# A change to a kernel

A Trainium2 kernel in Tile for eight cores. Each change is traced through the code before it is run; then its result is given, and at the end why.

## The inputs

From the reference program:

~~~python
D_MODEL = 1024
BATCH = 1
SEQ = 512
DEPTH = 2
GRID_W = 64
CTX_LEN = 256
N_EVEN = (DEPTH + 1) // 2
N_ODD = DEPTH // 2
H_A = 4
DK_A = 128
DV_A = 128
H_B = 4
DK_B = 64
DV_B = 128
CONV_W = 3
CHUNK = 32
MIX_W = H_A * DV_A + H_B * DV_B
N_HEADS_C = 8
N_KV_C = 2
GROUP_C = N_HEADS_C // N_KV_C
HEAD_DIM = 128
AXIS_DIM = HEAD_DIM // 2
Q_BLOCK = 128
ROPE_THETA = 10000.0
D_QKV_C = (N_HEADS_C + 2 * N_KV_C) * HEAD_DIM
D_FF = ((8 * D_MODEL // 3 + 255) // 256) * 256
AB_SPLIT = (H_A * DK_A, H_A * DV_A, H_A * DV_A, H_A * DK_A, H_A * DK_A,
            2 * H_B * DK_B, H_B * DV_B, H_B * DV_B, 4 * H_B)
D_AB_IN = sum(AB_SPLIT)
kernel_name = "hybrid_hgrn2_mlstm_gqa_prefix_dit"
_drawn_inputs = setup_float32
def setup_float32(seed: int = 0) -> dict:
    key = jax.random.key(0)
    ks = jax.random.split(key, 20)
    f32 = jnp.float32
    def nrm(k, shape, s):
        return jax.random.normal(k, shape, f32) * s
    ig_b = nrm(ks[11], (N_EVEN, 2, H_B), 0.01)
    fg_b = jnp.linspace(3.0, 6.0, H_B, dtype=f32) + nrm(ks[12], (N_EVEN, 2, H_B), 0.01)
    return {
        "x": nrm(ks[0], (BATCH, SEQ, D_MODEL), 1.0),
        "c": nrm(ks[1], (BATCH, D_MODEL), 1.0),
        "ctx": nrm(ks[2], (BATCH, CTX_LEN, D_MODEL), 1.0),
        "c_ctx": nrm(ks[3], (D_MODEL,), 1.0),
        "ada_w": nrm(ks[4], (DEPTH, D_MODEL, 6 * D_MODEL), 0.5 * D_MODEL ** -0.5),
        "ada_b": nrm(ks[5], (DEPTH, 6 * D_MODEL), 0.02),
        "norm_g": 1.0 + nrm(ks[6], (DEPTH, 4, D_MODEL), 0.02),
        "ffn_w_in": nrm(ks[7], (DEPTH, D_MODEL, 2 * D_FF), D_MODEL ** -0.5),
        "ffn_w_out": nrm(ks[8], (DEPTH, D_FF, D_MODEL), D_FF ** -0.5),
        "ab_w_in": nrm(ks[9], (N_EVEN, D_MODEL, D_AB_IN), D_MODEL ** -0.5),
        "ab_conv": nrm(ks[10], (N_EVEN, CONV_W, 2 * H_B * DK_B), CONV_W ** -0.5),
        "ab_gate_b": jnp.stack([ig_b, fg_b], axis=2).reshape(N_EVEN, 4, H_B),
        "hgrn_lb": nrm(ks[13], (2, DEPTH + 1, H_A * DK_A), 0.1),
        "ab_out_g": 1.0 + nrm(ks[14], (N_EVEN, MIX_W), 0.02),
        "ab_w_out": nrm(ks[15], (N_EVEN, MIX_W, D_MODEL), MIX_W ** -0.5),
        "attn_w_qkv": nrm(ks[16], (N_ODD, D_MODEL, D_QKV_C), D_MODEL ** -0.5),
        "attn_qk_g": 1.0 + nrm(ks[17], (N_ODD, 2, HEAD_DIM), 0.02),
        "attn_w_out": nrm(ks[18], (N_ODD, N_HEADS_C * HEAD_DIM, D_MODEL), (N_HEADS_C * HEAD_DIM) ** -0.5),
    }
def setup_float32(seed=0):
    import zlib
    import numpy as np
    out = dict(_drawn_inputs(seed))
    spreads = {}
    factors = {'norm_g': 2.846, 'hgrn_lb': 5.124, 'ab_out_g': 8.0, 'attn_qk_g': 8.0}
    for name, (base, spread) in spreads.items():
        noise = np.random.default_rng([zlib.crc32(name.encode()), seed]).standard_normal(out[name].shape)
        drawn = base * np.exp(spread * noise) if base else spread * noise
        out[name] = __import__('jax').numpy.asarray(drawn.astype(out[name].dtype))
    for name, factor in factors.items():
        out[name] = (out[name] * factor).astype(out[name].dtype)
    return out
def setup_inputs():
    return {k: jnp.asarray(v).astype(jnp.bfloat16) for k, v in setup_float32(0).items()}
~~~

## The kernel

This version passes the check below. Parts that the changes do not touch are left out, as marked.

~~~python
import numpy as np
import ml_dtypes
import concourse.bass as bass
from concourse import mybir
AF = mybir.ActivationFunctionType
OP = mybir.AluOpType
AX = mybir.AxisListType
BF = mybir.dt.bfloat16
H = mybir.dt.float16
F32 = mybir.dt.float32
RG = [list(range(8))]
EPS = 1e-6
NCTX, NLAT, NT = 256, 512, 768
SEGS = [(256, 512), (0, 256)]
# ... lines 15 to 17 left out
def _consts():
    p = np.arange(128)
    ident = np.eye(128)
# ... lines 21 to 38 left out
def kernel(tc, ins, outs):
# ... lines 40 to 57 left out
    xT = cp.tile([128, 8, 96], H, name="xT")
# ... lines 59 to 61 left out
    smT = cp.tile([128, 80], F32, name="smT")
    ropeT = cp.tile([128, 2, 64], H, name="ropeT")
    w_about = wp0.tile([128, 8, 1024], BF, name="w_about")
    w_in0 = wp0.tile([128, 8, 2, 352], BF, name="w_in0", tag="w_in")
    w_out0 = wp0.tile([128, 8, 3, 1024], BF, name="w_out0", tag="w_out")
    ident = None
# ... lines 68 to 90 left out
    ident = cb[:, 0:128]
# ... lines 92 to 95 left out
    drf = cp.tile([128, 1], F32, name="drf")
    ndrf = cp.tile([128, 1], F32, name="ndrf")
# ... lines 98 to 118 left out
    def after(late, early):
        tc.add_manual_dep(late.ins, early.ins.name, SYNC, reason="hold the bulk load back")
    NOSYNC = mybir.DependencyInfo(mybir.DependencyClass.NoSync, mybir.DependencyReason.DATA)
    def order(late, early):
        tc.add_manual_dep(late.ins, early.ins.name, NOSYNC, reason="issue order")
    class Chain:
        def __init__(self, depth, gate=None):
            self.q, self.depth, self.gate = [], depth, gate
        def __call__(self, out, in_):
            d = nc.sync.dma_start(out=out, in_=in_)
            if len(self.q) >= self.depth:
                after(d, self.q[-self.depth])
            elif self.gate is not None:
                after(d, self.gate)
            self.q.append(d)
            return d
# ... lines 135 to 141 left out
        for R in range(8):
# ... lines 143 to 145 left out
    def load_w(ch, dst, src, pieces):
        n = src.shape[0] // 128
        st = n // pieces
        for i in range(pieces):
            ch(dst[:, i * st:(i + 1) * st, :],
               src[i * st * 128:(i + 1) * st * 128, :].rearrange("(k p) n -> p k n", p=128))
    ps = open_pool(tc.psum_pool(name="ps", bufs=6))
    def mm_ps(name, shape=(128, 512), dt=F32):
        return ps.tile(list(shape), dt, name=name, tag="mm")
    def hg_ps(name, shape=(128, 512), dt=F32):
        return ps.tile(list(shape), dt, name=name, tag="hg", bufs=2)
# ... lines 157 to 187 left out
    adaB = sp1.tile([128, 10240], BF, name="adaB")
# ... lines 189 to 219 left out
    csil = sc.tile([128, 2], H, name="csil")
    nc.vector.tensor_mul(csil[:], c2[:], ce[:])
    def ada_mm(pt, wt, nt, t0=0):
        for t in range(t0, nt):
            nc.tensor.matmul(pt[:, t, :], lhsT=wt[:, t * 128:t * 128 + 128], rhs=csil[:], start=True, stop=True)
# ... lines 225 to 229 left out
    with tc.collective(replica_groups=RG, shared_outs=[m0r[:]], sems=1) as cc:
        cc.remote_dma_broadcast_einops(m0r[:], a0s[:], remote_sem=cc.sems[0], repeat="R p f -> S p R f")
        cc.wait_inc(cc.sems[0], 16, acquire=[m0r[:]])
# ... lines 233 to 251 left out
    for i in range(6):
# ... lines 253 to 265 left out
        for j in range(4):
# ... lines 267 to 270 left out
            if i % 2 == 1:
                v = 0 if i < 4 else 1
                for f in (2 * j, 2 * j + 1):
                    dst = hT[:, f, col - 128:col + 128]
                    if f % 2 == 0:
                        nc.vector.tensor_scalar(dst, pxs[j][:, 0, :], A0[:, f, v:v + 1], sc_v[:, f, v:v + 1], OP.mult, OP.add)
                    else:
                        nc.scalar.activation(dst, pxs[j][:, 1, :], AF.Identity, scale=A0[:, f, v:v + 1], bias=sc_v[:, f, v:v + 1])
    lastmm = [None]
    def proj_fm(widx):
        tiles = []
        for (c0, n) in SEGS:
            pt = mm_ps("pj")
            for k in range(8):
                lastmm[0] = nc.tensor.matmul(pt[:, 0:n], lhsT=wqz[:, k, widx, :], rhs=hT[:, k, c0:c0 + n], start=(k == 0), stop=(k == 7))
            tiles.append((pt, c0, n))
        return tiles
    NTB = [128, NT]
    qa = sc.tile(NTB, H, name="qa")
    sg = sc.tile(NTB, F32, name="sg")
    gate = sc.tile(NTB, F32, name="gate")
    gpre = sc.tile(NTB, F32, name="gpre")
    qkx = sc.tile(NTB, F32, name="qkx")
    qkh = sc.tile(NTB, H, name="qkh")
    qk = sc.tile(NTB, H, name="qk")
    kb = sc.tile([64, NT], H, name="kb")
# ... lines 297 to 300 left out
    m1r = sc.tile([128, 8, 160], F32, name="m1r")
    grecv = cp.tile([128, 8, 96], H, name="grecv")
# ... lines 303 to 305 left out
    sc2 = s2.__enter__()
    coll = tc.collective(replica_groups=RG, shared_outs=[m1r[:], grecv[:], orecv[0][:], orecv[1][:]], sems=4)
    cc = coll.__enter__()
    def slots(buf3):
        return (buf3[:, :, 0:32], buf3[:, ::-1, 32:64], buf3[:, :, 64:80], buf3[:, ::-1, 80:96])
    def sigmoid_(t):
        nc.scalar.activation(t, t, AF.Exp, scale=-1.0)
        nc.scalar.activation(t, t, AF.Ln, bias=1.0)
        nc.scalar.activation(t, t, AF.Exp, scale=-1.0)
    zclamp = []
    for pt, c0, n in proj_fm(1):
        zclamp.append(nc.vector.tensor_scalar(sg[:, c0:c0 + n], pt[:, 0:n], -80.0, None, OP.max))
        sigmoid_(sg[:, c0:c0 + n])
# ... lines 319 to 324 left out
    psm2 = hg_ps("psm2", (128, 6), BF)
    nc.tensor.transpose(psm2[:], sm2[:], idb[0:6, 0:6])
    first = nc.vector.tensor_copy(smT[:, 74:80], psm2[:])
    after(first, zclamp[-1])
    nc.vector.tensor_reduce(lbm[:], smT[:, 74:77], AX.X, OP.max)
    nc.vector.tensor_scalar(lbe[:], smT[:, 74:77], lbm[:], None, OP.subtract)
    nc.scalar.activation(lbe[:], lbe[:], AF.Exp)
    nc.vector.tensor_reduce(lbs[:], lbe[:], AX.X, OP.add)
    nc.vector.reciprocal(lbs[:], lbs[:])
    nc.vector.tensor_mul(lb[:], lbe[:, 0:1], lbs[:])
    nc.vector.tensor_scalar(olb[:], lb[:], -1.0, 1.0, OP.mult, OP.add)
    nc.vector.tensor_scalar(nlb[:], olb[:], -1.0, None, OP.mult)
# ... lines 337 to 339 left out
    nc.vector.tensor_sub(wd[:], smT[:, 79:80], smT[:, 77:78])
    nc.vector.tensor_mul(wd[:], wd[:], drf[:])
    nc.vector.tensor_add(wl[:], smT[:, 77:78], wd[:])
    nc.vector.tensor_sub(wr[:], smT[:, 79:80], wd[:])
# ... lines 344 to 346 left out
    nc.vector.tensor_scalar(mbig[:], tri, -1e30, 1e30, OP.mult, OP.add)
    zc = sc.tile([128, 1], F32, name="zc")
    nc.vector.memset(zc[:], 0.0)
    lf = sc2.tile(NTB, F32, name="lf")
    ka = sc2.tile(NTB, H, name="ka")
    nc.scalar.activation(lf[:], sg[:], AF.Ln, scale=olb[:], bias=lb[:])
    nc.vector.tensor_scalar(ka[:], sg[:], nlb[:], olb[:], OP.mult, OP.add)
    bb = sc2.tile(NTB, F32, name="bb")
    nc.vector.tensor_tensor_scan(bb[:], rmask[:], lf[:], 0.0, OP.mult, OP.add)
    b3 = bb[:].rearrange("p (c s) -> p c s", s=32)
    e1 = lf[:].rearrange("p (c s) -> p c s", s=32)
    nc.vector.tensor_tensor(e1, b3, b3[:, :, 15:16].to_broadcast([128, 24, 32]), OP.subtract)
    qt = sc2.tile([128, 24, 32], F32, name="qt")
    kt = sc2.tile([128, 24, 32], F32, name="kt")
    nc.scalar.activation(qt[:], e1, AF.Exp)
    nc.scalar.activation(kt[:], e1, AF.Exp, scale=-1.0)
    cm = sc2.tile([128, 24], F32, name="cm")
    cl = sc2.tile([128, 24], F32, name="cl")
    cml = sc2.tile([128, 24], F32, name="cml")
    nc.scalar.activation(cm[:], b3[:, :, 15], AF.Exp)
    nc.scalar.activation(cl[:], b3[:, :, 31], AF.Exp)
    nc.scalar.activation(cml[:], e1[:, :, 31], AF.Exp)
    qa3 = qa[:].rearrange("p (c s) -> p c s", s=32)
    ka3 = ka[:].rearrange("p (c s) -> p c s", s=32)
    nc.vector.tensor_mul(kt[:], ka3, kt[:])
    kh = sc2.tile([128, 24, 32], H, name="kh")
    nc.vector.tensor_tensor(kh[:], kt[:], cml[:].unsqueeze(2).to_broadcast([128, 24, 32]), OP.mult)
    QA = sc2.tile([128, 6, 16, 32], H, name="QA")
    kb4 = sc2.tile([128, 6, 4, 32], H, name="kb4")
    qt4 = qt[:].rearrange("p (b j) s -> p b j s", j=4)
# ... lines 377 to 379 left out
    def bc(a):
        return a.unsqueeze(2).to_broadcast([128, 6, 32])
    g2 = sc2.tile([128, 6, 6], F32, name="g2")
    nc.gpsimd.tensor_mul(g2[:, :, 4], cl4[:, :, 2], cl4[:, :, 3])
    nc.gpsimd.tensor_mul(g2[:, :, 5], g2[:, :, 4], cl4[:, :, 1])
    dblk = sc2.tile([128, 6], F32, name="dblk")
    nc.gpsimd.tensor_mul(dblk[:], g2[:, :, 5], cl4[:, :, 0])
    nc.gpsimd.tensor_tensor(kb4[:, :, 0, :], kh4[:, :, 0, :], bc(g2[:, :, 5]), OP.mult)
    nc.gpsimd.tensor_tensor(kb4[:, :, 1, :], kh4[:, :, 1, :], bc(g2[:, :, 4]), OP.mult)
    nc.gpsimd.tensor_tensor(kb4[:, :, 2, :], kh4[:, :, 2, :], bc(cl4[:, :, 3]), OP.mult)
    nc.gpsimd.tensor_copy(kb4[:, :, 3, :], kh4[:, :, 3, :])
    for b in range(6):
        pt = mm_ps("pv")
# ... lines 393 to 395 left out
        nc.scalar.copy(vab[:, b, :], pt[:, 0:256])
        nc.vector.tensor_copy(gts[:, b, :], pt[:, 256:272])
    dgw = sc2.tile([128, 3, 128], H, name="dgw")
    for j, tap in enumerate((smT[:, 78:79], wl[:], wr[:])):
        nc.vector.tensor_scalar(dgw[:, j, :], ident, tap, None, OP.mult)
    c80 = sc2.tile([128, 1], F32, name="c80")
# ... lines 402 to 405 left out
    gsl = sc2.tile([128, 2, 6], F32, name="gsl")
    hv = nc.vector.snap(vp % 4 + drv * 8)
    nc.vector.tensor_copy(gsl[:, 1, :].unsqueeze(2), gts[:, :, bass.ds(hv + 4, 1)])
    nc.vector.tensor_copy(gsl[:, 0, :].unsqueeze(2), gts[:, :, bass.ds(hv, 1)])
    lsa = sc2.tile([128, 6], F32, name="lsa")
    lsm = sc2.tile([128, 2, 6], F32, name="lsm")
    nls = sc2.tile([128, 2, 6], F32, name="nls")
    ig, fg = gsl[:, 0, :], gsl[:, 1, :]
    nc.scalar.activation(lsa[:], fg, AF.Abs)
    nc.scalar.activation(lsa[:], lsa[:], AF.Exp, scale=-1.0)
# ... lines 416 to 418 left out
    nc.vector.tensor_tensor_scan(lsm[:, 1, 1:6], onesf[:, 0:5], lsm[:, 0, 0:5], 0.0, OP.mult, OP.add)
    nc.vector.tensor_scalar(nls[:], lsm[:], -1.0, None, OP.mult)
    for pt, c0, n in proj_fm(0):
        nc.scalar.copy(qa[:, c0:c0 + n], pt[:, 0:n])
    def bcn(a, n):
        return a.unsqueeze(3).to_broadcast([128, 6, n, 32])
    def seg(widx, c0, n):
        pt = mm_ps("pj")
        for k in range(8):
            lastmm[0] = nc.tensor.matmul(pt[:, 0:n], lhsT=wqz[:, k, widx, :], rhs=hT[:, k, c0:c0 + n], start=(k == 0), stop=(k == 7))
        return pt
    Q4 = QA[:].rearrange("p b (j t) s -> p b j t s", t=4)
    def qa_slots(eng, b0, b1):
        nb = b1 - b0
        q4, c4 = Q4[:, b0:b1], cl4[:, b0:b1]
        def bn(a, n):
            return a.unsqueeze(3).to_broadcast([128, nb, n, 32])
        eng.tensor_tensor(q4[:, :, :, 0, :], qt4[:, b0:b1], bn(cm4[:, b0:b1], 4), OP.mult)
        eng.tensor_tensor(q4[:, :, 0:3, 1, :], q4[:, :, 1:4, 0, :], bn(c4[:, :, 0:3], 3), OP.mult)
        eng.tensor_tensor(q4[:, :, 0:2, 2, :], q4[:, :, 1:3, 1, :], bn(c4[:, :, 0:2], 2), OP.mult)
# ... lines 439 to 444 stand in the diff
    nc.tensor.matmul(pac[:], lhsT=idf[:], rhs=ig, start=False, stop=True)
    nc.vector.tensor_copy(acol[:], pac[:])
    ktp = hg_ps("ktp", (128, 6, 128), H)
    for blk in range(6):
        nc.tensor.transpose(ktp[:, blk, :], kb4[:, blk].rearrange("p j s -> p (j s)"), ident)
    ktok = qk[:].rearrange("p (b t) -> p b t", t=128)
    nc.scalar.copy(ktok, ktp[:])
    aP = [mm_ps("aP0"), mm_ps("aP1")]
    for b in range(6):
        nc.tensor.matmul(aP[b // 4][:, (b % 4) * 128:(b % 4) * 128 + 128], lhsT=acol[:, b:b + 1].to_broadcast([128, 128]), rhs=idf[:], start=True, stop=True)
    nc.vector.tensor_mul(qt[:], qa3, qt[:])
    qa_slots(nc.gpsimd, 4, 6)
    pbr = hg_ps("pbr", (6, 128))
    nc.tensor.matmul(pbr[:], lhsT=nls[:, 0, :], rhs=trif[:], start=True, stop=False)
    nc.tensor.matmul(pbr[:], lhsT=nls[:, 1, :], rhs=onesf[:], start=False, stop=True)
    brow = sc2.tile([6, 128], F32, name="brow")
    nc.vector.tensor_copy(brow[:], pbr[:])
    bd = nc.dram_tensor("brow_d", [6, 128], F32)
    bB = bb
    bw = nc.sync.dma_start(out=bd[:, :], in_=brow[:])
    br = nc.sync.dma_start(out=bB[:], in_=bd[:, :].flatten().unsqueeze(0).to_broadcast([128, NT]))
    after(br, bw)
    pj = []
    for c0, n in SEGS:
        pt = seg(3, c0, n)
        nc.scalar.activation(qkh[:, c0:c0 + n], pt[:, 0:n], AF.Copy)
    nc.vector.tensor_tensor_scan(MT[:, 0:512], aP[0][:], zc[:].to_broadcast([128, 512]), 0.0, OP.max, OP.max)
    nc.vector.tensor_tensor_scan(MT[:, 512:768], aP[1][:, 0:256], zc[:].to_broadcast([128, 256]), MT[:, 511:512], OP.max, OP.max)
    dg3 = lf[:].rearrange("p (b t) -> p b t", t=128)
    nc.gpsimd.tensor_tensor(dg3, MT[:].rearrange("p (b t) -> p b t", t=128), mbig[:].unsqueeze(1).to_broadcast([128, 6, 128]), OP.add)
    nc.gpsimd.tensor_tensor(dg3, dg3, acol[:].unsqueeze(2).to_broadcast([128, 6, 128]), OP.subtract)
    qa_slots(nc.vector, 0, 4)
    Wd = sc2.tile([128, 6, 128], H, name="Wd")
    Wo = [sc2.tile([128, 640 - 128 * i], H, name=f"Wo{i}") for i in range(5)]
    def weights(i):
        nc.scalar.activation(Wo[i][:], MT[:, i * 128 + 128:NT], AF.Exp, scale=-1.0, bias=acol[:, i:i + 1])
    Asb = ka[:].rearrange("p (b t) -> p b t", t=128)
    U = []
    def hgrn_mm(g0, g1):
        pA = mm_ps("pA", (128, 4, 128))
        ng_ = g1 - g0
        nc.tensor.matmul(pA[:, 0:ng_, :], lhsT=zer[:], rhs=zer[:].unsqueeze(1).to_broadcast([128, ng_, 128]), start=True, stop=True)
        for blk in range(g0, g1):
            for i in range(4):
                nc.tensor.matmul(pA[32 * i:32 * i + 32, blk - g0, 32 * i:32 * i + 32], lhsT=kt[:, blk * 4 + i, :], rhs=qt[:, blk * 4 + i, :], start=False, stop=True, skip_group_check=True)
# ... lines 490 to 492 left out
        nc.vector.tensor_mul(Asb[:, g0:g1, :], pA[:, 0:ng_, :], tri.unsqueeze(1).to_broadcast([128, ng_, 128]))
    def hgrn_u(g0, g1):
        pU = mm_ps("pU", (128, 4, 128))
        for blk in range(g0, g1):
            nc.tensor.matmul(pU[:, blk - g0, :], lhsT=ktok[:, blk, :], rhs=vab[:, blk, 0:128], start=True, stop=True)
            U.append(pU[:, blk - g0, :])
    S32 = sg[:, 0:640].rearrange("p (b e) -> p b e", e=128)
    Sbf = qa[:, 0:640].rearrange("p (b t) -> p b t", t=128)
    def hgrn_s(blk):
        if blk == 0:
            nc.vector.tensor_copy(S32[:, 0, :], U[0])
        else:
            nc.vector.scalar_tensor_tensor(S32[:, blk, :], S32[:, blk - 1, :], dblk[:, blk:blk + 1], U[blk], OP.mult, OP.add)
        nc.vector.tensor_copy(Sbf[:, blk, :], S32[:, blk, :])
    def hgrn_o(b0, n, dst):
        nb = 1 if n == 16 else 2
        po = hg_ps("po", (128, 2, 128))
# ... lines 510 to 513 left out
        nc.scalar.mul(dst, po[:, 0:nb, :].rearrange("p b (s c) -> p (b s) c", c=n), 0.125)
    gl, glb, gc, gcb = slots(gsend)
    lastden = [None]
    def mlstm_head(i):
        t0 = i * 128
        Pt = sc2.tile([128, NT], H, name="Pt", tag="Pt", bufs=2)
        ps_ = []
        for (h, lo, hi) in ((0, max(t0, 0), 512), (1, max(t0, 512), 768)):
            if lo < hi:
                pS = mm_ps("pS")
                nc.tensor.matmul(pS[:, 0:hi - lo], lhsT=kb[:, t0:t0 + 128], rhs=qk[0:64, lo:hi], start=True, stop=True)
                ps_.append((h, lo, hi, pS))
        return Pt, ps_
    def mlstm_mul(i, Pt, ps_):
        t0 = i * 128
        for h, lo, hi, pS in ps_:
            if lo == t0:
                nc.vector.tensor_mul(Pt[:, t0:t0 + 128], pS[:, 0:128], Wd[:, i, :])
            if hi > max(lo, t0 + 128):
                l2 = max(lo, t0 + 128)
                nc.vector.tensor_mul(Pt[:, l2:hi], pS[:, l2 - lo:hi - lo], Wo[i][:, l2 - t0 - 128:hi - t0 - 128])
    def mlstm_acc(i, Pt, ps_):
        for h, lo, hi, pS in ps_:
# ... lines 537 to 544 stand in the diff
        nc.vector.scalar_tensor_tensor(dn[:, lo:hi], den[h][:, 0:hi - lo], -1.0, em[:, lo:hi], OP.mult, OP.max)
        nc.vector.tensor_max(dn[:, lo:hi], dn[:, lo:hi], den[h][:, 0:hi - lo])
        nc.scalar.activation(dn[:, lo:hi], dn[:, lo:hi], AF.Ln)
        nc.scalar.activation(dn[:, lo:hi], dn[:, lo:hi], AF.Exp, scale=-1.0)
    def finish_b(h):
        lo, hi = ((0, 512), (512, 768))[h]
        for c0, n, dst in ((0, 16, ocB), (128, 16, odB), (256, 32, oaB), (512, 32, obB)):
            if lo <= c0 < hi:
                nc.vector.scalar_tensor_tensor(dst, num[h][:, c0 - lo:c0 - lo + 8 * n].rearrange("p (s c) -> p s c", c=n), 0.125, dn[:, c0:c0 + 8 * n].rearrange("p (s c) -> p s c", c=n), OP.mult, OP.mult)
    gg = cp.tile([128, 8, 96], H, name="gg")
    def par(l, k):
        j = (k - 2) * 8 if l == 0 else 32 + k * 8
        return m1[:, j:j + 8, :]
    def times_g(t2, l, k, plus1):
        t = cp.tile([128, 8, 2], H, name=f"par{l}{k}")
        if plus1:
            nc.gpsimd.tensor_scalar(t[:], t2, 1.0, None, OP.add)
# ... lines 562 to 604 stand in the diff
    def osums(s):
        for lo, hi in ((0, 64), (64, 96)):
            t = nc.vector.tensor_add(osum[s][:, :, lo:hi], orecv[s][:, 0:4, lo:hi], orecv[s][:, 4:8, lo:hi][:, :, ::-1])
        return t
    cur = mlstm_head(0)
    oa_, ob_, oc_, od_ = slots(osend[0])
    hgrn_o(0, 16, oc_)
    hgrn_o(1, 16, od_)
# ... lines 613 to 619 stand in the diff
    den = [den0[:], num[1][:, 1, :]]
    num = [num[0][:], num[1][:, 0, :]]
    for i in range(6):
        mlstm_mul(i, *cur)
# ... lines 624 to 656 stand in the diff
    cc.wait_inc(cc.sems[1], 16, acquire=[grecv[:]])
    nc.vector.tensor_tensor(gg[:, 0:4, :], grecv[:, 0:4, :], smT[:, 64:68].unsqueeze(2).to_broadcast([128, 4, 96]), OP.mult)
    finish_b(1)
    cc.remote_dma_broadcast_einops(orecv[1][:], osend[1][:], remote_sem=cc.sems[3], rearrange="R p S f -> S p R f")
    cc.wait_inc(cc.sems[0], 16, acquire=[m1r[:]])
    nc.gpsimd.tensor_add(m1r[:, 0:4, :], m1r[:, 0:4, :], m1r[:, 4:8, :])
    nc.gpsimd.tensor_add(m1r[:, 0:2, :], m1r[:, 0:2, :], m1r[:, 2:4, :])
    nc.gpsimd.tensor_add(m1r[:, 0, :], m1r[:, 0, :], m1r[:, 1, :])
    nc.gpsimd.tensor_tensor(m1[:], m1r[:, 0, :].rearrange("p (t v) -> p t v", v=2), abT[:, 16:96].unsqueeze(2).to_broadcast([128, 80, 2]), OP.add)
# ... lines 666 to 680 stand in the diff
    B10 = par(1, 0)
    G11 = times_g(par(1, 2), 1, 1, False)
    A12 = times_g(par(1, 4), 1, 2, True)
    B12 = par(1, 3)
    G12 = times_g(par(1, 5), 1, 3, False)
    coll.__exit__(None, None, None)
    s2.__exit__(None, None, None)
    s1.__exit__(None, None, None)
    s1b.__exit__(None, None, None)
    wp1 = open_pool(tc.sbuf_pool(name="wp1", bufs=1, reuse_waits="tile"))
    w_qkv = wp1.tile([128, 8, 1536], BF, name="w_qkv")
    w_ao = wp1.tile([128, 8, 1024], BF, name="w_ao")
    r = open_pool(tc.sbuf_pool(name="rows", bufs=1, reuse_waits="tile"))
    EXP, RSQ = "natural_log_exp_and_others", "abs_reciprocal_sqrt_and_small"
    lasta = [None]
# ... lines 696 to 703 left out
    def rstd_(dst, src, eps):
        used(nc.scalar.activation(dst, src, AF.Abs_reciprocal_sqrt, bias=eps[:]))
# ... lines 706 to 714 left out
    osum[1] = r.tile([128, 4, 96], H, name="osum1")
    osq[1] = r.tile([128, 4, 96], BF, name="osq1")
    og1 = r.tile([128, 4, 96], H, name="og1")
    ors1 = r.tile([128, 4, 96], H, name="ors1")
    ogs = (og0, og1[:])
    py = [mm_ps("pyab0", (128, 4, 96)), mm_ps("pyab1", (128, 4, 96))]
    for t in py:
        nc.tensor.matmul(t[:], lhsT=zer[:], rhs=w_about[:, 0, 0:384].rearrange("p (a b) -> p a b", b=96), start=True, stop=True)
    def oproj_ab(s, f0, f1):
        for f in range(f0, f1):
            for k in range(4 * s, 4 * s + 4):
                nc.tensor.matmul(py[f // 4][:, f % 4, :], lhsT=w_about[:, k, f * 128:f * 128 + 128], rhs=ogs[s][:, k - 4 * s, :], start=False, stop=(k == 7), skip_group_check=True)
    table(RSQ)
    pw = hg_ps("pw0")
    for _ in range(6):
        nc.tensor.matmul(pw[:], lhsT=ident, rhs=w_about[:, 0, 0:512], start=True, stop=True)
    oproj_ab(0, 0, 8)
# ... lines 732 to 743 stand in the diff
            nc.tensor.matmul(pst[:, 0:n], lhsT=inv1024[:], rhs=sq[:, f, :], start=(f == 0), stop=(f == 7))
        return rstd_from(pst[:, 0:n], n, name, eps)
    def bcol(t2, lo, cnt, f0, f1):
        v = 0 if lo < 64 else 1
        return t2[:, f0:f1, v:v + 1].to_broadcast([128, f1 - f0, cnt])
    class Res:
        def __init__(self, py, G, n, tag, eps=epsc, off=0):
            (self.lo, self.cnt), self.py, self.G, self.tag, self.eps, self.off = n, py, G, tag, eps, off
            self.sq = rb.tile([128, 8, self.cnt], BF, name="sq" + tag, tag=f"sq{self.cnt}", bufs=2)
            self.yg = rb.tile([128, 8, self.cnt], H, name="yg" + tag, tag=f"yg{self.cnt}", bufs=2)
        def half(self, hh):
            src = self.py[hh][:, :, self.off:self.off + self.cnt]
            nc.scalar.activation(self.sq[:, hh * 4:hh * 4 + 4, :], src, AF.Square)
            nc.vector.tensor_mul(self.yg[:, hh * 4:hh * 4 + 4, :], src, bcol(self.G, self.lo, self.cnt, hh * 4, hh * 4 + 4))
        def stats(self):
            self.rs = row_sum_rstd(self.sq, self.cnt, "rs" + self.tag, self.eps)
        def add(self, eng=None, parts=((0, 8),)):
            eng = eng or nc.vector
            for f0, f1 in parts:
                x = xT[:, f0:f1, self.lo:self.lo + self.cnt]
                eng.tensor_mul(self.yg[:, f0:f1, :], self.yg[:, f0:f1, :], self.rs[:].unsqueeze(1).to_broadcast([128, f1 - f0, self.cnt]))
                eng.tensor_add(x, x, self.yg[:, f0:f1, :])
    class Mod:
        def __init__(self, dst, A, B, n, tag):
            (self.lo, self.cnt), self.dst, self.A, self.B, self.tag = n, dst, A, B, tag
            self.sq = rb.tile([128, 8, self.cnt], BF, name="msq" + tag, tag=f"sq{self.cnt}", bufs=2)
            self.xa = rb.tile([128, 8, self.cnt], H, name="xa" + tag, tag=f"yg{self.cnt}", bufs=2)
        def head(self, eng=None):
            x = xT[:, :, self.lo:self.lo + self.cnt]
            nc.scalar.activation(self.sq[:], x, AF.Square)
            (eng or nc.vector).tensor_mul(self.xa[:], x, bcol(self.A, self.lo, self.cnt, 0, 8))
        def stats(self):
            self.rs = row_sum_rstd(self.sq, self.cnt, "mrs" + self.tag)
        def half(self, hh, eng=None):
# ... lines 778 to 784 stand in the diff
        t.stats()
# ... lines 786 to 791 stand in the diff
            nc.tensor.matmul(pw[:, 0:512], lhsT=ident, rhs=src, start=True, stop=True)
    def ffn(l, w_in, w_out, segs, A, B, before):
        hs, hr, mid, mr = {}, {}, {}, {}
        for (lo, cnt) in segs:
            t = f"{l}{lo}"
            hs[lo] = r.tile([128, 8, cnt], H, name="hs" + t)
            hr[lo] = [r.tile([128, 8, 4, cnt], H, name=f"hr{t}{hh}") for hh in range(2)]
            mid[lo] = r.tile([128, 3, 8, cnt], H, name="mid" + t)
            mr[lo] = r.tile([128, 3, 8, cnt], H, name="mr" + t)
        with tc.collective(replica_groups=RG, shared_outs=[h[:] for lo, _ in segs for h in hr[lo]], sems=2 * len(segs)) as cc:
            for i, (lo, cnt) in enumerate(segs):
# ... lines 803 to 813 stand in the diff
        for (lo, cnt) in segs:
            N = 8 * cnt
            with tc.collective(replica_groups=RG, shared_outs=[mr[lo][:]], sems=3, stream=f"m{lo}") as cc:
                pgu = [(mm_ps("pg"), mm_ps("pu")) for ft in range(3)]
                for hh in range(2):
                    for ft in range(3):
                        M = 128 if ft < 2 else 96
                        pg, pu = pgu[ft]
                        for gu, pt in ((0, pg), (1, pu)):
                            for k in range(4):
                                nc.tensor.matmul(pt[0:M, 0:N], lhsT=w_in[:, hh * 4 + k, gu, ft * 128:ft * 128 + M], rhs=hr[lo][hh][:, :, k, :], start=(hh == 0 and k == 0), stop=(hh == 1 and k == 3))
                        if hh == 0:
                            continue
                        gc = r.tile([128, 512], F32, name="gc", tag="gc", bufs=2)
                        sgm = r.tile([128, 512], F32, name="sgm", tag="sgm", bufs=2)
                        g_ = nc.vector.tensor_scalar(gc[0:M, 0:N], pg[0:M, 0:N], -80.0, None, OP.max)
                        if l == 0 and lo == 0 and ft == 0:
                            load_w(Chain(2, g_), w_ao, ins["attn_w_out"][0], 8)
                        used(nc.scalar.activation(sgm[0:M, 0:N], gc[0:M, 0:N], AF.Exp, scale=-1.0))
                        nc.scalar.activation(sgm[0:M, 0:N], sgm[0:M, 0:N], AF.Ln, bias=1.0)
                        lasta[0] = nc.scalar.activation(sgm[0:M, 0:N], sgm[0:M, 0:N], AF.Exp, scale=-1.0)
                        nc.vector.scalar_tensor_tensor(gc[0:M, 0:N], pu[0:M, 0:N], 1.0 / 16, gc[0:M, 0:N], OP.mult, OP.mult)
                        nc.vector.tensor_mul(mid[lo][0:M, ft].rearrange("p s c -> p (s c)"), gc[0:M, 0:N], sgm[0:M, 0:N])
                        cc.remote_dma_broadcast_einops(mr[lo][0:M, ft], mid[lo][0:M, ft], remote_sem=cc.sems[ft], rearrange="R p S f -> S p R f")
                for ft in range(3):
                    M = 128 if ft < 2 else 96
                    cc.wait_inc(cc.sems[ft], 16, acquire=[mr[lo][0:M, ft]])
        def out_proj(py, lo, f0, f1, ks=None):
            k0, k1 = ks or (0, 24)
            for f in range(f0, f1):
                for k in range(k0, k1):
                    ft, R = divmod(k, 8)
                    M = 128 if ft < 2 else 96
                    nc.tensor.matmul(py[f // 4][:, f % 4, :], lhsT=w_out[0:M, R, ft, f * 128:f * 128 + 128], rhs=mr[lo][0:M, ft, R, :], start=(ks is None and k == 0), stop=(k == 23), skip_group_check=ks is not None)
# ... lines 848 to 853 left out
    nc.vector.tensor_scalar(gq[:], smT[:, 72:73], float(128 ** -0.5), None, OP.mult)
    kvr = {lo: rb.tile([128, 8, 4, cnt], H, name=f"kvr{lo}") for lo, cnt in ((0, 64), (64, 32))}
    kvs_c = {lo: rb.tile([128, 4, cnt], H, name=f"kvs{lo}") for lo, cnt in ((0, 64), (64, 32))}
    class QKN:
        def __init__(self, psrc, nh, g, dst, ncols, tag, rope):
            self.psrc, self.nh, self.g, self.dst, self.ncols, self.tag, self.rope = psrc, nh, g, dst, ncols, tag, rope
# ... lines 860 to 863 left out
        def stats(self):
            self.pn = hg_ps("pn" + self.tag, (128, self.nh, self.ncols))
            nc.tensor.matmul(self.pn[:].rearrange("p a b -> p (a b)"), lhsT=inv128[:], rhs=self.sq[:].rearrange("p a b -> p (a b)"), start=True, stop=True)
            rstd_(self.rs[:], self.pn[:], epsc)
        def norm(self):
            if not self.rope:
                nc.vector.scalar_tensor_tensor(self.dst, self.psrc, self.g, self.rs[:], OP.mult, OP.mult)
                return
            self.qn = r.tile([128, self.nh, self.ncols], H, name="qn" + self.tag)
            nc.vector.scalar_tensor_tensor(self.qn[:], self.psrc, self.g, self.rs[:], OP.mult, OP.mult)
        def rot(self):
            sh = [128, self.nh, 64]
            pr = hg_ps("pr" + self.tag, (128, self.nh, 64))
            nc.tensor.matmul(pr[:], lhsT=rotT, rhs=self.qn[:], start=True, stop=True)
            t1 = r.tile(sh, H, name="qt1" + self.tag)
            t2 = r.tile(sh, H, name="qt2" + self.tag)
            nc.vector.tensor_mul(t1[:], self.qn[:], ropeT[:, 0, :].unsqueeze(1).to_broadcast(sh))
            nc.vector.tensor_mul(t2[:], pr[:], ropeT[:, 1, :].unsqueeze(1).to_broadcast(sh))
            nc.vector.tensor_add(self.dst, t1[:], t2[:])
    ra = Res(py, G01, (0, 64), "a")
    rc = Res(py, G01, (64, 32), "ac", off=64)
    def lat_out():
        oproj_ab(1, 0, 4)
        ra.half(0)
        oproj_ab(1, 4, 8)
        ra.half(1)
        ra.stats()
        ra.add()
    def ctx_out():
# ... lines 893 to 898 stand in the diff
    kvcc = kvc.__enter__()
    man = tc.manual_schedule(engines={ET.PE, ET.Activation, ET.DVE})
    man.__enter__()
    table(RSQ)
    def kv_mm(pkv, lo, cnt):
        for h in range(4):
            for k in range(8):
                nc.tensor.matmul(pkv[:, h, :], lhsT=w_qkv[:, k, (8 + h) * 128:(9 + h) * 128], rhs=h1[:, k, lo:lo + cnt], start=(k == 0), stop=(k == 7))
    def q_mm(pq_, ha, hb):
        for h in range(ha, hb):
            for k in range(8):
                nc.tensor.matmul(pq_[:, h % 4, :], lhsT=w_qkv[:, k, h * 128:h * 128 + 128], rhs=h1[:, k, 0:64], start=(k == 0), stop=(k == 7))
    def kv_send(lo):
        kvcc.remote_dma_broadcast_einops(kvr[lo][:].rearrange("p r k c -> p r (k c)"), kvs_c[lo][:].rearrange("p k c -> p (k c)"), remote_sem=kvcc.sems[0 if lo == 0 else 1], repeat="R p f -> S p R f")
    pyl = [mm_ps(f"pyl{i}", (128, 4, 64)) for i in range(2)]
    pyc = [mm_ps(f"pyc{i}", (128, 4, 32)) for i in range(2)]
# ... lines 915 to 921 left out
    rl.add()
# ... lines 923 to 932 left out
    pkl = mm_ps("pkl", (128, 4, 64))
    kv_mm(pkl, 0, 64)
    rc.stats()
    kl = QKN(pkl[:, 0:2, :], 2, smT[:, 73:74], kvs_c[0][:, 0:2, :], 64, "k0", True)
    kl.square()
    nc.scalar.copy(kvs_c[0][:, 2:4, :], pkl[:, 2:4, :])
    rc.add()
    pq = [mm_ps(f"pq{i}", (128, 4, 64)) for i in range(2)]
# ... lines 941 to 955 left out
    pkc = mm_ps("pkc", (128, 4, 32))
    kv_mm(pkc, 64, 32)
    kc = QKN(pkc[:, 0:2, :], 2, smT[:, 73:74], kvs_c[64][:, 0:2, :], 32, "k64", False)
    kc.square()
    nc.scalar.copy(kvs_c[64][:, 2:4, :], pkc[:, 2:4, :])
# ... lines 961 to 971 left out
    for i in range(2):
        kvcc.wait_inc(kvcc.sems[i], 16, acquire=[kvr[64 * i][:]])
# ... lines 974 to 993 left out
    for g in range(4):
        p_ = mm_ps(f"pml{g}")
        nc.tensor.matmul(p_[:], lhsT=q2(g), rhs=kvr[0][:, :, g // 2, :], start=True, stop=True)
        pml.append(p_)
# ... lines 998 to 1001 left out
    for g2_ in range(2):
        p_ = mm_ps(f"pmc{g2_}", (128, 2, 256))
        for g in (2 * g2_, 2 * g2_ + 1):
            nc.tensor.matmul(p_[:, g % 2, :], lhsT=q2(g), rhs=kvr[64][:, :, g // 2, :], start=True, stop=True)
        pmc.append(p_)
    for g2_ in range(2):
# ... lines 1008 to 1011 left out
        nc.vector.tensor_scalar(nm[:, 2 * g2_:2 * g2_ + 2], nm[:, 2 * g2_:2 * g2_ + 2], -1.0, None, OP.mult)
        if g2_ == 0:
            ch2 = Chain(3, mlast)
# ... lines 1015 to 1017 left out
    for kv in range(2):
        pv = hg_ps("pvl", (128, 6, 128), H)
        for b in range(6):
            nc.tensor.transpose(pv[:, b, :], vt[:, kv, b * 128:b * 128 + 128], ident)
        pvs.append(pv)
    P, PT = [], []
    def exps(g):
        p_ = r.tile([128, NT], H, name=f"P{g}")
        nc.scalar.activation(p_[:, 0:512], pml[g][:], AF.Exp, bias=nm[:, g:g + 1], accum_out=sm_[:, g, 0:1])
        nc.scalar.activation(p_[:, 512:768], pmc[g // 2][:, g % 2, :], AF.Exp, bias=nm[:, g:g + 1], accum_out=sm_[:, g, 1:2])
        P.append(p_)
    def scale_(g):
        nc.vector.tensor_add(rd[:, g:g + 1], sm_[:, g, 0:1], sm_[:, g, 1:2])
        nc.vector.reciprocal(rd[:, g:g + 1], rd[:, g:g + 1])
        nc.vector.tensor_scalar(P[g][:], P[g][:], rd[:, g:g + 1], None, OP.mult)
    def trans(g):
        p_ = mm_ps(f"ppt{g}", (128, 6, 128), H)
        for b in range(6):
            nc.tensor.transpose(p_[:, b, :], P[g][:, b * 128:b * 128 + 128], ident)
        PT.append((p_, r.tile([128, 6, 128], H, name=f"PT{g}")))
    def ptcopy(g, eng, a=0, b=6):
        p_, t_ = PT[g]
        (nc.vector.tensor_copy if eng == "v" else nc.scalar.copy)(t_[:, a:b, :], p_[:, a:b, :])
# ... lines 1041 to 1044 left out
    def oproj(ka, kb_, f0=0, f1=8):
        for f in range(f0, f1):
# ... lines 1047 to 1053 left out
    nc.scalar.copy(vtok[:, 0], pvs[0][:])
# ... lines 1055 to 1057 left out
    nc.scalar.copy(vtok[:, 1], pvs[1][:])
# ... lines 1059 to 1065 left out
    pov = hg_ps("pov", (128, 4, 128))
# ... lines 1067 to 1075 left out
    py = [mm_ps(f"pyao{i}", (128, 4, 64)) for i in range(2)]
# ... lines 1077 to 1095 left out
    py = [mm_ps(f"pyo{i}", (128, 4, 64)) for i in range(2)]
# ... lines 1097 to 1105 left out
    rl.add(parts=((0, 4), (4, 8)))
    xs = r.tile([64, 2, 512], BF, name="xs")
    xr = [r.tile([64, 8, 512], BF, name=f"xr{hh}") for hh in range(2)]
    with tc.collective(replica_groups=RG, shared_outs=[xr[0][:], xr[1][:]], sems=2) as cc:
        for hh in range(2):
# ... lines 1111 to 1114 left out
            cc.remote_dma_broadcast_einops(xr[hh][:], xs[:, hh, :], remote_sem=cc.sems[hh], repeat="R p f -> S p R f")
        for hh in range(2):
            cc.wait_inc(cc.sems[hh], 16, acquire=[xr[hh][:]])
# ... lines 1118 to 1124 left out
~~~

## The check

Each version is built for the chip and then run in the instruction-level simulator with its race detector on. The run must end, and the outputs must be finite and agree with the reference within bounds. A version can fail by a data race, a semaphore race, a deadlock, NaN or inf, wrong values, a read of memory that it has not written, or a refusal by the build. The simulator fills memory that was never written with NaN and refuses most reads of bytes that still belong to an earlier tile. Tile gives a tile its slot at its first write; tiles of one tag take their slots in the order in which the code first writes them, while other ready work may be reordered; a deadlock over slots is found when the kernel is built. The race detector takes semaphore waits and drains, with what follows from them, as order. Queue order serves between TensorE's matmuls and transposes, except in the row-tile case below; on another engine it does not order a compute instruction's write after an earlier compute instruction's read, whatever the distance. It also counts as data races, when nothing orders them, two engines on one PSUM bank and 32-partition quadrant, reads included; two matmuls from different row tiles of one tiling mode into one bank and quadrant; and two Pool instructions in which different Q7 cores both read or both write the same 16 partitions, the cores being counted from each operand's start partition. A wait on an engine's compute instruction covers its earlier compute instructions. Most reads of SBUF or PSUM bytes last written under another tensor's name are refused, padding included.

## Change 1, to the kernel above

~~~diff
--- before.py
+++ after.py
@@ -439,6 +439,10 @@
         eng.tensor_tensor(QA[:, b0:b1, 3, :], QA[:, b0:b1, 6, :], c4[:, :, 0].unsqueeze(2).to_broadcast([128, nb, 32]), OP.mult)
     MT = sc2.tile(NTB, F32, name="MT")
     acol = sc2.tile([128, 6], F32, name="acol")
+    pa1 = hg_ps("pa1", (128, 80, 2))
+    ada_mm(pa1, adaB, 36)
+    a1s = sc2.tile([128, 160], F32, name="a1s")
+    nc.vector.tensor_copy(a1s[:, 0:72], pa1[:, 0:36, :].rearrange("p t v -> p (t v)"))
     pac = hg_ps("pac", (128, 6))
     nc.tensor.matmul(pac[:], lhsT=trif[:], rhs=nls[:, 0, :], start=True, stop=False)
     nc.tensor.matmul(pac[:], lhsT=onesf[:], rhs=nls[:, 1, :], start=False, stop=False)
@@ -537,8 +541,8 @@
             last = 3 if h == 0 else 5
             nc.tensor.matmul(num[h][:, lo - h * 512:hi - h * 512], lhsT=vab[:, i, 128:256], rhs=Pt[:, lo:hi], start=(i == 0), stop=(i == last), skip_group_check=True)
             lastden[0] = nc.tensor.matmul(den[h][:, lo - h * 512:hi - h * 512], lhsT=ones[:], rhs=Pt[:, lo:hi], start=(i == 0), stop=(i == last), skip_group_check=True)
-    em = qkx
-    dn = gpre
+    em = qt[:].rearrange("p c s -> p (c s)")
+    dn = kt[:].rearrange("p c s -> p (c s)")
     oaB, obB, ocB, odB = slots(osend[1])
     def finish_a(h):
         lo, hi = ((0, 512), (512, 768))[h]
@@ -562,43 +566,49 @@
             t2 = t[:]
         nc.gpsimd.tensor_tensor(t[:], t2, ng(l, k).unsqueeze(2).to_broadcast([128, 8, 2]), OP.mult)
         return t
-    weights(0)
-    hgrn_u(0, 4)
-    hgrn_u(4, 5)
     pcs = []
     for c0, n in SEGS:
         pc = mm_ps("pc")
         nc.tensor.matmul(pc[:, 0:n], lhsT=dgw[:, 0, :], rhs=qkh[:, c0:c0 + n], start=True, stop=False, skip_group_check=True)
         nc.tensor.matmul(pc[:, 1:n], lhsT=dgw[:, 1, :], rhs=qkh[:, c0:c0 + n - 1], start=False, stop=False, skip_group_check=True)
         nc.tensor.matmul(pc[:, 0:n - 1], lhsT=dgw[:, 2, :], rhs=qkh[:, c0 + 1:c0 + n], start=False, stop=True, skip_group_check=True)
-        t = qkx[:, c0:c0 + n]
+        pcs.append(pc)
+        if len(pcs) == 1:
+            hgrn_u(0, 4)
+            hgrn_u(4, 5)
+    segs_ = [qkx[:, c0:c0 + n] for c0, n in SEGS]
+    for t, pc, (c0, n) in zip(segs_, pcs, SEGS):
         nc.scalar.activation(t, pc[:, 0:n], AF.Relu, bias=c80[:])
+    for t in segs_:
         nc.scalar.activation(t, t, AF.Exp, scale=-1.0, bias=c80[:])
+    for t in segs_:
         nc.scalar.activation(t, t, AF.Ln, bias=1.0)
+    for t in segs_:
         nc.scalar.activation(t, t, AF.Exp, scale=-1.0)
-        pcs.append(pc)
+    weights(0)
     for blk in range(5):
         hgrn_s(blk)
+    pa2 = hg_ps("pa2", (128, 44, 2))
+    for t in range(36, 80):
+        nc.tensor.matmul(pa2[:, t - 36, :], lhsT=adaB[:, t * 128:t * 128 + 128], rhs=csil[:], start=True, stop=True)
     hgrn_mm(0, 4)
     hgrn_mm(4, 6)
+    nc.vector.tensor_copy(a1s[:, 72:160], pa2[:].rearrange("p t v -> p (t v)"))
+    cc.remote_dma_broadcast_einops(m1r[:], a1s[:], remote_sem=cc.sems[0], repeat="R p f -> S p R f")
     gp = [seg(2, *SEGS[0])]
-    for (c0, n), pc in zip(SEGS, pcs):
-        nc.vector.tensor_mul(qk[:, c0:c0 + n], qkx[:, c0:c0 + n], pc[:, 0:n])
-        pk = mm_ps("pk")
-        nc.tensor.matmul(pk[0:64, 0:n], lhsT=ident[:, 64:128], rhs=qk[:, c0:c0 + n], start=True, stop=True)
-        nc.scalar.activation(kb[:, c0:c0 + n], pk[0:64, 0:n], AF.Copy, scale=0.125)
-        if c0 > 0:
-            pa1 = hg_ps("pa1", (128, 80, 2))
-            ada_mm(pa1, adaB, 48)
-        else:
-            ada_mm(pa1, adaB, 80, 48)
-    a1s = sc2.tile([128, 160], F32, name="a1s")
-    nc.vector.tensor_copy(a1s[:], pa1[:].rearrange("p t v -> p (t v)"))
-    cc.remote_dma_broadcast_einops(m1r[:], a1s[:], remote_sem=cc.sems[0], repeat="R p f -> S p R f")
+    c0, n = SEGS[0]
+    nc.vector.tensor_mul(qk[:, c0:c0 + n], qkx[:, c0:c0 + n], pcs[0][:, 0:n])
+    pk0 = mm_ps("pk")
+    nc.tensor.matmul(pk0[0:64, 0:n], lhsT=ident[:, 64:128], rhs=qk[:, c0:c0 + n], start=True, stop=True)
     nc.scalar.activation(Wd[:], dg3, AF.Exp, scale=-1.0)
-    c0, n = SEGS[0]
-    nc.vector.tensor_scalar(gate[:, c0:c0 + n], gp[0][:, 0:n], -80.0, None, OP.max)
-    nc.vector.tensor_scalar(gpre[:, c0:c0 + n], gp[0][:, 0:n], ndrf[:], drf[:], OP.mult, OP.add)
+    nc.scalar.activation(kb[:, c0:c0 + n], pk0[0:64, 0:n], AF.Copy, scale=0.125)
+    c1, n1 = SEGS[1]
+    nc.vector.tensor_mul(qk[:, c1:c1 + n1], qkx[:, c1:c1 + n1], pcs[1][:, 0:n1])
+    pk1 = mm_ps("pk")
+    nc.tensor.matmul(pk1[0:64, 0:n1], lhsT=ident[:, 64:128], rhs=qk[:, c1:c1 + n1], start=True, stop=True)
+    nc.vector.tensor_sub(em, bB[:], MT[:])
+    nc.vector.tensor_scalar(kb[:, c1:c1 + n1], pk1[0:64, 0:n1], 0.125, None, OP.mult)
+    nc.vector.tensor_scalar(em, em, 44.0, None, OP.min)
     osum = [sc2.tile([128, 4, 96], H, name="osum0"), None]
     osq = [sc2.tile([128, 4, 96], BF, name="osq0"), None]
     ors0 = sc2.tile([128, 4, 96], H, name="ors0")
@@ -613,7 +623,6 @@
     hgrn_o(2, 32, oa_)
     hgrn_o(4, 32, ob_)
     cc.remote_dma_broadcast_einops(orecv[0][:], osend[0][:], remote_sem=cc.sems[2], rearrange="R p S f -> S p R f")
-    gp.append(seg(2, *SEGS[1]))
     weights(1)
     num = [mm_ps("num0"), mm_ps("num1", (128, 2, 256))]
     den0 = mm_ps("den0")
@@ -624,33 +633,33 @@
         nxt = mlstm_head(i + 1) if i < 5 else None
         mlstm_acc(i, *cur)
         if i == 0:
+            c0, n = SEGS[0]
+            nc.vector.tensor_scalar(gate[:, c0:c0 + n], gp[0][:, 0:n], -80.0, None, OP.max)
+            nc.vector.tensor_scalar(gpre[:, c0:c0 + n], gp[0][:, 0:n], ndrf[:], drf[:], OP.mult, OP.add)
+            gp.append(seg(2, *SEGS[1]))
+            nc.scalar.activation(em, em, AF.Exp)
+        if i == 2:
             c0, n = SEGS[1]
             nc.vector.tensor_scalar(gate[:, c0:c0 + n], gp[1][:, 0:n], -80.0, None, OP.max)
             nc.vector.tensor_scalar(gpre[:, c0:c0 + n], gp[1][:, 0:n], ndrf[:], drf[:], OP.mult, OP.add)
             nc.scalar.activation(gate[:], gate[:], AF.Exp, scale=-1.0)
-            weights(2)
             nc.scalar.activation(gate[:], gate[:], AF.Ln, bias=1.0)
             nc.scalar.activation(gate[:], gate[:], AF.Exp, scale=-1.0)
             for dst, c0, n in ((gl, 256, 32), (glb, 512, 32), (gc, 0, 16), (gcb, 128, 16)):
                 nc.gpsimd.tensor_mul(dst, gate[:, c0:c0 + 8 * n].rearrange("p (s c) -> p s c", c=n), gpre[:, c0:c0 + 8 * n].rearrange("p (s c) -> p s c", c=n))
             cc.remote_dma_broadcast_einops(grecv[:], gsend[:], remote_sem=cc.sems[1], rearrange="R p S f -> S p R f")
-        if i == 1:
-            weights(3)
-            weights(4)
-            nc.vector.tensor_sub(em[:], bB[:], MT[:])
-        if i == 2:
-            nc.vector.tensor_scalar(em[:], em[:], 44.0, None, OP.min)
-            nc.scalar.activation(em[:], em[:], AF.Exp)
+        if i + 2 < 5:
+            weights(i + 2)
         if i == 3:
-            finish_a(0)
-        if i == 4:
             cc.wait_inc(cc.sems[2], 16, acquire=[orecv[0][:]])
             osums(0)
             nc.scalar.activation(osq[0][:], osum[0][:], AF.Square)
+        if i == 3:
             pq0 = hg_ps("pq0", (128, 4, 96))
             nc.tensor.matmul(pq0[:].rearrange("p a b -> p (a b)"), lhsT=inv128[:], rhs=osq[0][:].rearrange("p a b -> p (a b)"), start=True, stop=True)
             nc.scalar.activation(ors0[:], pq0[:], AF.Ln, bias=eps8[:])
             nc.scalar.activation(ors0[:], ors0[:], AF.Exp, scale=-0.5)
+            finish_a(0)
         cur = nxt
     finish_a(1)
     finish_b(0)
@@ -666,15 +675,14 @@
     G01 = times_g(par(0, 2), 0, 1, False)
     A02 = times_g(par(0, 4), 0, 2, True)
     B02 = par(0, 3)
+    nc.vector.tensor_mul(osum[0][:], osum[0][:], gg[:, 0:4, :])
+    og0 = grecv[:, 0:4, :]
+    nc.vector.tensor_mul(og0, osum[0][:], ors0[:])
+    for lo, hi in ((0, 64), (64, 96)):
+        nc.vector.tensor_tensor(gg[:, 4:8, lo:hi], grecv[:, 4:8, lo:hi][:, :, ::-1], smT[:, 68:72].unsqueeze(2).to_broadcast([128, 4, hi - lo]), OP.mult)
     pxo = hg_ps("pxo", (128, 8, 96), BF)
     for f in range(8):
         nc.tensor.transpose(pxo[:, f, :], xo[:, f * 128:f * 128 + 128], idb[0:96, 0:96])
-    nc.vector.tensor_copy(xT[:], pxo[:])
-    for lo, hi in ((0, 64), (64, 96)):
-        nc.vector.tensor_tensor(gg[:, 4:8, lo:hi], grecv[:, 4:8, lo:hi][:, :, ::-1], smT[:, 68:72].unsqueeze(2).to_broadcast([128, 4, hi - lo]), OP.mult)
-    nc.vector.tensor_mul(osum[0][:], osum[0][:], gg[:, 0:4, :])
-    og0 = grecv[:, 0:4, :]
-    nc.vector.tensor_mul(og0, osum[0][:], ors0[:])
     cc.wait_inc(cc.sems[3], 16, acquire=[orecv[1][:]])
     G02 = times_g(par(0, 5), 0, 3, False)
     A10 = times_g(par(1, 1), 1, 0, True)
@@ -732,12 +740,11 @@
     last = osums(1)
     nc.scalar.activation(osq[1][:], osum[1][:], AF.Square)
     nc.vector.tensor_mul(osum[1][:], osum[1][:], gg[:, 4:8, :])
+    nc.vector.tensor_copy(xT[:], pxo[:])
     pq1 = mm_ps("pq1", (128, 4, 96))
     nc.tensor.matmul(pq1[:].rearrange("p a b -> p (a b)"), lhsT=inv128[:], rhs=osq[1][:].rearrange("p a b -> p (a b)"), start=True, stop=True)
     rstd_(ors1[:], pq1[:], eps8)
     nc.vector.tensor_mul(og1[:], osum[1][:], ors1[:])
-    ch1 = Chain(3, last)
-    load_w(ch1, w_qkv, ins["attn_w_qkv"][0], 8)
     def row_sum_rstd(sq, n, name, eps=epsc):
         pst = hg_ps("prs", (128, 96))
         for f in range(8):
@@ -778,7 +785,7 @@
             eng = eng or nc.vector
             f0, f1 = hh * 4, hh * 4 + 4
             eng.tensor_mul(self.xa[:, f0:f1, :], self.xa[:, f0:f1, :], self.rs[:].unsqueeze(1).to_broadcast([128, 4, self.cnt]))
-            eng.tensor_tensor(self.dst[:, f0:f1, :], self.xa[:, f0:f1, :], bcol(self.B, self.lo, self.cnt, f0, f1), OP.add)
+            self.last = eng.tensor_tensor(self.dst[:, f0:f1, :], self.xa[:, f0:f1, :], bcol(self.B, self.lo, self.cnt, f0, f1), OP.add)
     def mod_rows(dst, A, B, n, tag, done):
         t = Mod(dst, A, B, n, tag)
         t.head()
@@ -786,6 +793,7 @@
         for hh in range(2):
             t.half(hh)
             done(hh)
+        return t
     def warm(n, src):
         pw = hg_ps("pw")
         for _ in range(n):
@@ -803,11 +811,11 @@
                 def send(hh):
                     cc.remote_dma_broadcast_einops(hr[lo][hh][:].rearrange("p r k c -> p r (k c)"), hs[lo][:, hh * 4:hh * 4 + 4, :].rearrange("p k c -> p (k c)"), remote_sem=cc.sems[2 * i + hh], repeat="R p f -> S p R f")
                 before[i]()
-                mod_rows(hs[lo], A, B, (lo, cnt), f"{l}{lo}", send)
-                if i == 0:
-                    warm(10, hs[0][:].rearrange("p k c -> p (k c)"))
+                tm = mod_rows(hs[lo], A, B, (lo, cnt), f"{l}{lo}", send)
             table(EXP)
             man.__exit__(None, None, None)
+            if l == 0:
+                load_w(Chain(3, tm.last), w_qkv, ins["attn_w_qkv"][0], 8)
             for i, (lo, cnt) in enumerate(segs):
                 for hh in range(2):
                     cc.wait_inc(cc.sems[2 * i + hh], 16, acquire=[hr[lo][hh][:]])
@@ -893,6 +901,7 @@
         rc.half(0)
         rc.half(1)
         rc.stats()
+        warm(3, w_about[:, 0, 0:512])
         rc.add()
     fo0 = ffn(0, w_in0, w_out0, [(0, 64), (64, 32)], A02, B02, (lat_out, ctx_out))
     kvc = tc.collective(replica_groups=RG, shared_outs=[kvr[0][:], kvr[64][:]], sems=2, stream="kv")
~~~

### Trace

1. The hunks in order.
 - `pa1`: tiles t=0..35 go into tag "hg" ahead of `pac`, then into `a1s[:, 0:72]`.
 - `em`/`dn`: moved from `qkx`/`gpre` to flat views of `qt`/`kt`.
 - Middle block: `pc` now precedes `hgrn_u`; the Relu/Exp/Ln/Exp passes run in four loops; `pa2` (hg, 44x2) is new; the `m1r` send is earlier; `kb`'s second part goes to VectorE; `em` is formed early.
 - mLSTM loop: gate work, `weights`, the `sems[2]` wait and `finish_a(0)` change trips.
 - After the loop: the `og0` lines move up and the `pxo` copy moves past `coll.__exit__`.
 - FFN: the `w_qkv` load moves into `ffn`, gated by `tm.last`; `warm` moves to `ctx_out`.

2. `pa1` and `pa2`. `ada_mm(pa1, adaB, 36)` writes t=0..35, and the copy reads exactly `pa1[:, 0:36, :]`, 72 values. The loop `range(36, 80)` fills `pa2[:, 0..43]`, 88 values into `a1s[:, 72:160]`. 72+88=160, so the whole of `a1s` is written before `remote_dma_broadcast_einops(m1r[:], a1s[:]...)`. Each matmul has `start=True` and none accumulates, so clearing bits in the bank does no harm. 640 B and 352 B each fit one 2 KiB bank.

3. Can tag "hg" (two slots) block? First writes run `pa1, pac, ktp, pbr, pa2, po...`. `pa1` is freed by the `a1s` copy, `pac` by `acol`, `ktp` by the scalar copy, `pbr` by `brow`, `pa2` by its copy. Each of those reads depends only on earlier work. `adaB` is loaded in left-out lines, so the gate of that load cannot be seen. Nothing printed makes it wait on a later matmul.

4. `em` over `qt`. `qt` is [128,24,32] fp32, so the view is [128,768], matching `bB[:]` and `MT[:]`. The last printed readers of `qt` are `qa_slots(nc.vector, 0, 4)`, `qa_slots(nc.gpsimd, 4, 6)` and `rhs=qt[:, blk * 4 + i, :]` in `hgrn_mm`. All stand before `tensor_sub(em, bB[:], MT[:])`, and the view belongs to tile `qt`, so Tile tracks the write after those reads. `bB` is filled by `br`, which `after(br, bw)` holds behind the DRAM write. The clamp to 44 comes before `activation(em, em, AF.Exp)`, so the exponential cannot overflow.

5. `dn` over `kt`. `finish_a` first writes it at trip 3; `lhsT=kt[...]` was read in `hgrn_mm`. `finish_a`, `finish_b` slice `dn[:, ...]`, valid on an access pattern. `gpre` and `qkx` lose an alias, which only loosens order.

6. `ktok` is a view of `qk`, read by `hgrn_u`. Does the new `tensor_mul(qk[:, c0:c0 + n], ...)` clobber it too soon? `hgrn_u(0, 4)` and `hgrn_u(4, 5)` are still traced before it, inside the first `pc` trip. The write follows those reads by dependency.

7. Segments: `SEGS` = (256,512),(0,256). `pcs[0]` has 512 columns and is paired with `SEGS[0]`; `pcs[1]` has 256 and is paired with `SEGS[1]`. Both `qkx` parts finish the four passes before their `tensor_mul`. `kb` is [64,768]: columns 256..767 from ScalarE, 0..255 from VectorE reading PSUM and writing fp16 to SBUF, which is legal. Both are written before `mlstm_head(0)`.

8. Tag "mm", six slots. First writes: `pc0, pU0, pU1, pc1, pA0, pA1` fill them. `gp0` needs a seventh: `pU0` is freed after `hgrn_s(3)`, which depends on nothing later. `pk0` and `pk1` reuse `pU1` and `pA` slots. At `mlstm_head(0)` the live ones are `gp0` and two `pS`. Trip 0: `mlstm_mul(0)` frees two, `mlstm_head(1)` takes two, then `num0`, `den0`, `num1` are first written: 1+2+3=6. Exactly full, but not over.

9. Trip 0 goes on: `gate`/`gpre` read `gp[0]` and free it, then `seg(2, *SEGS[1])` takes that slot: 3+2+1=6. Trip 1: two `pS` out, two in. Trip 2 reads `gp[1]` and frees it. `mlstm_head(4)` has t0=512, so one `pS`; trip 5 has `nxt = None`. No allocation waits on a later instruction. `num1` and `den[1]` keep their matmuls and order, so their bank's flags are untouched.

10. `weights`: 0 and 1 precede the loop, trips 0, 1, 2 make 2, 3, 4. `mlstm_mul(2)` at trip 2 reads `Wo[2]` from trip 0; `Wo[3]` comes from trip 1 and `Wo[4]` from trip 2. `mlstm_mul(5)` only uses `Wd`, since `max(512, 768) < 768` is false.

11. Gate: columns 256..767 are written at trip 0, 0..255 at trip 2, and the full `gate[:]` Exp follows both.

12. Collective order: `m1r`, `orecv[0]`, `grecv` (trip 2), the `sems[2]` wait (trip 3), `orecv[1]`. Every awaited send on each core is traced ahead of its wait, and each sem still has one send and one wait at 16. `finish_a(0)` follows `mlstm_acc(3)`, the last accumulation into `den[0]` (`last` is 3 for h == 0).

13. `og0` writes `grecv[:, 0:4]` before `gg[:, 4:8]` reads `grecv[:, 4:8]`: disjoint. `gg[:, 0:4]` read the first half earlier.

14. `pxo` now lives until `tensor_copy(xT[:], pxo[:])`. The only printed hg tile in between is `pw0`, which takes the second slot. `pool ps` stays open. The first printed reader of `xT` is `Res.add`, later. Lines 696–714 are partly left out; no printed line there needs `xT`.

15. `w_qkv`: `tm.last` is the last `tensor_tensor` of the context `Mod`, already traced, so the DMA gate points backwards. `w_ao` already loads inside a collective the same way, and `kv_mm` reads `w_qkv` after `ffn(0)`. `ch1` has no other printed use.

16. `warm(3, w_about[:, 0, 0:512])`: same operands as the `pw0` loop, 512 fp32 in one bank. It takes an hg slot after `rc.stats()`; the earlier `prs` has been read by then in program order under the manual schedule. The next `prs` can reuse `pw` once its matmuls end.

17. Weighing: no printed line gives a race, a missing writer or a slot cycle. The riskiest new access is `gp0` held into the loop with all six "mm" slots taken; the trip 0 reads of `gp[0]` ahead of `seg(2, *SEGS[1])` close it. What remains open is the unseen gate on the `adaB` load. The forecast is a pass.

Verdict before the run: it passes the check (chance of passing: 77 in 100).

### Result

The version passed the check.

## Why change 1 passed

A near version was refused by the build:

~~~text
AssertionError: matmul output free dimension mismatch: expected 352 (rhs free dimension), but got 512
~~~

From that version to this one (the hunks that bear on the fault; 12 others are left out):

~~~diff
--- before.py
+++ after.py
@@ -897,5 +902,5 @@
         rc.half(1)
         rc.stats()
-        warm(3, w_in0[:, 0, 0, 0:352])
+        warm(3, w_about[:, 0, 0:512])
         rc.add()
     fo0 = ffn(0, w_in0, w_out0, [(0, 64), (64, 32)], A02, B02, (lat_out, ctx_out))
~~~

The place where the build could most easily have refused the change is the new warm-up call in `ctx_out`. `warm` fixes its output width: each matmul writes `pw[:, 0:512]` with `lhsT=ident` and `rhs=src`. The caller must therefore pass a source of exactly 512 columns.

This version passes `w_about[:, 0, 0:512]`, a slice of a `[128, 8, 1024]` tile. That gives 512 moving columns against 512 output columns. The earlier `pw0` loop uses the same pair of operands, and 512 fp32 values fill one 2 KiB PSUM bank, the limit that the Trainium skill's PSUM page gives for one matmul output.

The near version called `warm(3, w_in0[:, 0, 0, 0:352])`. `w_in0` has only 352 columns in its last dimension, so the builder saw `expected 352 (rhs free dimension), but got 512` and stopped. Only one `warm` call is printed in either hunk side, and its operand is the line that differs.

The deciding rule comes from the message: outside the DoubleRow modes, a matmul's output free size must equal the free size of its `rhs`. The old call in `ffn`, `warm(10, hs[0][:].rearrange("p k c -> p (k c)"))`, kept it with 8 × 64 = 512 columns.

The trace in hindsight. The forecast was right. Step 16 decided it: `w_about[:, 0, 0:512]` matches the `pw0` loop and fits one bank, though it did not say that `pw[:, 0:512]` makes the width of `src` binding.

Step 10 is false in one operand: "`max(512, 768) < 768`". At i = 5, t0 = 640, so lo is 640 and the comparison is max(640, 768) = 768 < 768; it is still false, so the conclusion stands. Step 1 is false in one item: `finish_a(0)` does not change trips. It stands under `if i == 3:` before and after, and only moves behind the `ors0` lines of that trip.

The pass settles step 3's doubt about the unseen `adaB` load and step 14's about unseen lines, for the build and the simulator only. A chip run is not run.

To carry over. When a warm-up or helper matmul with a fixed output slice gets a new source operand, count that operand's free columns against the slice written inside the helper.
